# A change to a kernel

A Trainium2 kernel in raw Bass. Each change is traced through the code before it is run; then its result is given, and at the end why.

## The inputs

From the reference program:

~~~python
D_MODEL = 1024
BATCH = 1
SEQ = 2048
DEPTH = 2
DEC_BATCH = 1
DEC_SEQ = 64
PAST_LEN = 1024
CHUNK = 64
Q_BLOCK = 128
EPS = 1e-6
ROPE_BASE = 10000.0
MLA_HEADS = 8
QK_NOPE = 64
QK_ROPE = 32
V_HEAD = 64
Q_LORA = 384
KV_LORA = 256
M_HEADS = 4
M_DK = 64
M_DV = 128
G_HEADS = 8
G_DK = 128
G_DV = 128
CONV_W = 4
MIX_A = MLA_HEADS * V_HEAD + M_HEADS * M_DV
MIX_C = G_HEADS * G_DV
G_CONV_CH = 2 * G_HEADS * G_DK + G_HEADS * G_DV
IN_A_SIZES = (Q_LORA, KV_LORA, QK_ROPE, M_HEADS * M_DK, M_HEADS * M_DK, M_HEADS * M_DV,
              M_HEADS, M_HEADS, M_HEADS * M_DV, MIX_A)
IN_C_SIZES = (G_CONV_CH, G_HEADS, G_HEADS, MIX_C)
IN_A_DIM = sum(IN_A_SIZES)
IN_C_DIM = sum(IN_C_SIZES)
kernel_name = 'hybrid_mla_mlstm_gdn_stream_step'
~~~

The reference program's inputs, by name, type and shape:

~~~text
x_prompt: float32 [1, 2048, 1024]
x_sample: float32 [1, 64, 1024]
c_prompt: float32 [1, 1024]
c_sample: float32 [1, 1024]
cache_kv_latent: float32 [1, 1024, 256]
cache_k_rope: float32 [1, 1024, 32]
state_mlstm_C: float32 [1, 4, 64, 128]
state_mlstm_n: float32 [1, 4, 64]
state_mlstm_m: float32 [1, 4]
state_gdn_S: float32 [1, 8, 128, 128]
state_gdn_conv: float32 [1, 3, 3072]
a_w_ada: float32 [1024, 3072]
a_b_ada: float32 [3072]
a_g_norm: float32 [1024]
a_w_in: float32 [1024, 3240]
a_g_q_a: float32 [384]
a_w_q_b: float32 [384, 8, 96]
a_g_kv_a: float32 [256]
a_w_kv_b: float32 [256, 8, 128]
a_b_i: float32 [4]
a_b_f: float32 [4]
a_g_out: float32 [4, 128]
a_w_out: float32 [1024, 1024]
c_w_ada: float32 [1024, 3072]
c_b_ada: float32 [3072]
c_g_norm: float32 [1024]
c_w_in: float32 [1024, 4112]
c_w_conv: float32 [4, 3072]
c_a_log: float32 [8]
c_dt_bias: float32 [8]
c_g_out: float32 [128]
c_w_out: float32 [1024, 1024]
g_final: float32 [1024]
~~~

## The kernel

This version passes the check below. Parts that the changes do not touch are left out, as marked.

~~~python
from contextlib import ExitStack
import concourse.bass as bass
from concourse import mybir
F32 = mybir.dt.float32
ALU = mybir.AluOpType
ACT = mybir.ActivationFunctionType
AXX = mybir.AxisListType.X
P = 128
D = 1024
SEQ = 2048
DEC = 64
PAST = 1024
KD = D // P
NT = SEQ // P
NP = PAST // P
TS = NT
EPS = 1e-6
H, DN, DR, DV = 8, 64, 32, 64
DQ = DN + DR
QL, KVL = 384, 256
MH, MK, MV = 4, 64, 128
GH, GD, GC = 8, 128, 3072
# ... lines 23 to 30 left out
def rows(t):
    return DEC if isinstance(t, int) and t == TS else P
class Chain:
    def __init__(self, eng, sem, per_round=0):
        self.eng, self.sem, self.n, self.base, self.k = eng, sem, per_round, 0, 0
# ... lines 36 to 38 left out
    def link(self, ins):
        self.k += 1
        ins.then_inc(self.sem, 1)
        self.eng.wait_ge(self.sem, self.base + self.k)
# ... lines 43 to 52 left out
class Modulation:
    def __init__(self, nc, ctx, K, pre):
        self.nc, self.K = nc, K
        self.w = [ctx.enter_context(nc.sbuf_tensor(f"{pre}wada{j}", [P, KD, D], F32)) for j in range(2)]
        self.row = ctx.enter_context(nc.sbuf_tensor(pre + "mod_row", [2, 2 * D], F32))
# ... lines 58 to 66 left out
    def rows(self, pe, j):
        nc = self.nc
        pe.wait_ge(self.w_in[j], 16)
        for q in (2 * j, 2 * j + 1):
            if q >= 2:
                pe.wait_ge(self.row_out, q - 1)
            for k in range(KD):
                mm = nc.tensor.matmul(self.ps_row[q % 2][0:2, :], self.K["silu_c"][:, k:16:KD],
                                      self.w[j][:, k, q % 2 * 512:(q % 2 + 1) * 512],
                                      start=(k == 0), stop=(k == KD - 1))
            mm.then_inc(self.row_done, 1)
    def turn(self, pe):
# ... lines 79 to 89 left out
        nc, K, ch, mt = self.nc, self.K, Chain(dve, self.own), self.mt
# ... lines 91 to 95 left out
        ch.link(nc.vector.tensor_tensor(K["scale"][:, 0, :, :], mt[:, 8:16, :],
                                        K["cols"][:, 40:48].unsqueeze(2).broadcast_to([P, 8, 2]), ALU.mult))
class Past:
    def __init__(self, nc, ctx, K):
        self.nc, self.K = nc, K
        def sb(name, shape):
            return ctx.enter_context(nc.sbuf_tensor("b_" + name, shape, F32))
# ... lines 103 to 107 left out
        self.kT = sb("kT", [DQ, H, PAST])
        self.v = sb("v", [P, NP, H * DV])
        self.pst, self.psv, self.psk = (ctx.enter_context(nc.psum_tensor(f"b_ps{i}", [P, 512], F32)) for i in range(3))
# ... lines 111 to 148 left out
    def vector(self, dve, t):
        nc, kT, psk = self.nc, self.kT, self.psk
# ... lines 151 to 162 left out
        def sb(name, shape):
            return ctx.enter_context(nc.sbuf_tensor(name, shape, F32))
# ... lines 165 to 267 left out
        for dst, c0 in ((wk, 0), (wv, DN)):
            sp.dma_start(dst[:, k, :].rearrange("p (h d) -> p h d", d=DN),
                         w[k * P:(k + 1) * P, :, c0:c0 + DN]).then_inc(loaded, 16)
def project_a(nc, io, sc, K):
    with ExitStack() as ctx:
        def sb(name, shape):
            return ctx.enter_context(nc.sbuf_tensor("a_" + name, shape, F32))
        def sem(name):
            return nc.alloc_semaphore("a_" + name)
# ... lines 277 to 292 left out
        qT = sb("qT", [DQ, H, P])
        kT = sb("kT", [DQ, H, P])
# ... lines 295 to 298 left out
        CA, CC = D // NT, 3 * D // NT
# ... lines 300 to 303 left out
        bank = [ctx.enter_context(nc.psum_tensor(f"a_bank{i}", [P, 512], F32)) for i in range(4)]
# ... lines 305 to 393 left out
        def _(pe):
# ... lines 395 to 401 left out
            def claim(name, t):
                b, c = slot(name, t)
                if later(c - 1):
                    pe.wait_ge(freed[b], c - 1)
                return bank[b], filled[b]
            def proj(t, u, name, c0, w):
                n = rows(t)
                o, done = claim(name, t)
# ... lines 410 to 417 left out
            def body(t, u, i, nxt):
# ... lines 419 to 443 left out
                for half in range(2):
                    o, done = claim(f"q{half}", t)
# ... lines 446 to 449 left out
                o, done = claim("v", t)
# ... lines 451 to 454 left out
                o, done = claim("kT", t)
# ... lines 456 to 463 left out
                for half in range(2):
                    o, done = claim(f"qT{half}", t)
# ... lines 466 to 469 left out
                if n == P:
                    o, done = claim("ada", t)
# ... lines 472 to 478 left out
        def _(act):
# ... lines 480 to 496 left out
            def take(name, t):
                b, c = slot(name, t)
                act.wait_ge(filled[b], c)
                return bank[b], freed[b]
            square_x(0, 0, 0)
            turned_x(0, 0)
            def body(t, u, i, nxt):
# ... lines 504 to 507 left out
                for name, src, width, col in (("qa", qa, QL, 0), ("ckr", ckr, KVL, 1)):
                    b, c = slot(name, t)
                    act.wait_ge(freed[b], c)
                    ins = nc.scalar.activation(junk[:n, 0:width], src[:n, 0:width], ACT.Square,
                                               scale=float(width) ** -0.5, accum_out=ls[:n, col:col + 1])
# ... lines 513 to 530 left out
                for half in range(2):
                    o, free = take(f"q{half}", t)
                    nc.scalar.activation(qf[:n, half * 4:half * 4 + 4, :],
                                         o[:n, 0:384].rearrange("p (h d) -> p h d", d=DQ), ACT.Copy,
                                         scale=float(DQ) ** -0.5).then_inc(free, 1)
# ... lines 536 to 550 left out
                act.dma_start(sc["qT"][:, :, bass.ds(t * P, n)], qT[:, :, :n]).then_inc(st_q, 16)
                act.wait_ge(kT_out, t + 1)
                act.dma_start(sc["kT"][:, :, bass.ds(t * P, n)], kT[:, :, :n]).then_inc(st_k, 16)
            tile_rounds(act, body)
        @block.vector
        def _(dve):
            ch = Chain(dve, dve_own, 14)
            def scale_x(t, u):
                n = rows(t)
                dve.wait_ge(x_squared, t + 1)
                nc.vector.tensor_scalar(xs[:n, 1:2], xs[:n, 0:1], EPS, None, ALU.add).then_inc(x_mean, 1)
# ... lines 562 to 565 left out
            def take(name, t):
                b, c = slot(name, t)
                dve.wait_ge(filled[b], c)
                return bank[b], freed[b]
            scale_x(0, 0)
            def body(t, u, i, nxt):
# ... lines 572 to 582 left out
                nc.vector.tensor_scalar(ls[:n, 2:4], ls[:n, 0:2], EPS, None, ALU.add).then_inc(lat_mean, 1)
# ... lines 584 to 588 left out
                nc.vector.tensor_tensor(K["mif"][:n, bass.ds(t, 1), :].rearrange("p a g -> p (a g)"),
                                        o[:n, 0:8], K["b_if"][:n, :], ALU.add).then_inc(free, 1)
# ... lines 591 to 621 left out
                nc.vector.tensor_tensor(x2, rt[:n, 2], rt[:n, 3], ALU.add).then_inc(roped, 1)
# ... lines 623 to 627 left out
                nc.vector.tensor_copy(kT[0:DN, 1:H:2, :n], o[DN:P]).then_inc(free, 1)
# ... lines 629 to 636 left out
                nc.vector.tensor_copy(kT[DN:DQ, :, :n],
                                      psp[1][:DR, 256:256 + n].unsqueeze(1).broadcast_to([DR, H, n])).then_inc(kT_out, 1)
                if n == P:
                    o, free = take("ada", t)
                    dve.wait_ge(ada_in[u], 64 * (i + 1))
                    nc.vector.tensor_tensor(b_ada[u][:, :], o[0:2, 0:CA + CC], b_ada[u][:, :], ALU.add).then_inc(free, 1)
            tile_rounds(dve, body)
def attend(nc, io, sc, K):
    with ExitStack() as ctx:
        def sb(name, shape):
            return ctx.enter_context(nc.sbuf_tensor("c_" + name, shape, F32))
        def sem(name):
            return nc.alloc_semaphore("c_" + name)
        HALF = 8
        kT = sb("kT", [DQ, H, SEQ + DEC])
# ... lines 652 to 657 left out
        sums = [sb(f"sums{u}", [P, H, 2]) for u in range(2)]
# ... lines 659 to 678 left out
        (m_init, m_init_in, m_qkv_in, m_abs, m_log, m_lf, m_sums, m_sums_out, m_w, m_wr, m_wr_out, m_pm, m_pend, m_pend_out,
         m_pmT, m_M, m_args, m_Mr, m_Mr_out) = (
            sem(n) for n in ("m_init", "m_init_in", "m_qkv_in", "m_abs", "m_log", "m_lf", "m_sums", "m_sums_out", "m_w", "m_wr",
                             "m_wr_out", "m_pm", "m_pend", "m_pend_out", "m_pmT", "m_M", "m_args", "m_Mr", "m_Mr_out"))
        lf, lt, cum, tot, w, M, prev, mend, pend, ex, wr, pm, Mr, zr, low, zero, negI = (
# ... lines 684 to 690 left out
        order = [TS] + list(range(NT))
        N = H * len(order)
        keys = {t: (PAST + DEC if t == TS else (t + 1) * P) for t in order}
        tiles = {t: -(-keys[t] // P) for t in order}
# ... lines 695 to 701 left out
        piece_no, group_no, place, before_at, mask_no, parts_no = {}, {}, {}, {}, {}, {}
# ... lines 703 to 728 left out
        def _(sp):
            def load_q(k):
                t = order[k]
                n = rows(t)
                if k >= 2:
                    sp.wait_ge(scored, piece_no[(k - 1) * H - 1, pieces[order[k - 2]] - 1])
                sp.dma_start(q[k % 2][:, :, :n], sc["qT"][:, :, t * P:t * P + n]).then_inc(q_in[k % 2], 16)
            def load_s_keys(h):
                sp.dma_start(kT[:, h, PAST:2 * PAST], sc["pkT"][:, h, :]).then_inc(s_keys_in[h], 16)
                sp.dma_start(kT[:, h, 2 * PAST:], sc["kT"][:, h, SEQ:SEQ + DEC]).then_inc(s_keys_in[h], 16)
            def load_group(g):
                sp.dma_start(kT[:, :, g * 512:(g + 1) * 512],
                             sc["kT"][:, :, g * 512:(g + 1) * 512]).then_inc(keys_in[g], 16)
# ... lines 742 to 764 left out
        def _(pool):
# ... lines 766 to 772 left out
            put(K["m_C0"][:, :, :], 0.0, 5)
            for u in range(M_RING):
# ... lines 775 to 782 stand in the diff
                    pool.wait_ge(o_out, k - 1)
                pool.dma_start(gt[k % 2][:n, :], sc["ym"][t * P:t * P + n, S_G:S_G + 512]).then_inc(gt_in[k % 2], 16)
                if k >= 1:
                    m = rows(order[k - 1])
                    r = order[k - 1] * P
                    pool.wait_ge(o_out, k)
                    pool.dma_start(sc["mix"][r:r + m, 0:512], o_sb[(k - 1) % 2][:m, :]).then_inc(stored[(k - 1) % 2], 16)
            pool.wait_ge(o_out, NT + 1)
# ... lines 791 to 797 stand in the diff
                t, h = head(s)
                n, k = rows(t), at(t)
                if t == TS:
                    pe.wait_ge(s_keys_in[h], 32)
                elif h == 0 and t % 4 == 0:
                    pe.wait_ge(keys_in[t // 4], 16)
                if h == 0:
                    pe.wait_ge(q_in[k % 2], 16 * (k // 2 + 1))
                for i in range(pieces[t]):
                    if before_at[s, i]:
                        pe.wait_ge(expd, before_at[s, i])
                    c0, c1 = i * HALF * P, min((i + 1) * HALF * P, keys[t])
                    for a in range(c0, c1, 512):
                        b = min(a + 512, c1)
                        o = place[s, i] * HALF * P + a - c0
                        mm = nc.tensor.matmul(ps[:n, o:o + b - a], q[k % 2][:, h, :n],
                                              kT[:, h, col0[t] + a:col0[t] + b], start=True, stop=True)
                    mm.then_inc(scored, 1)
            def turn(s, g):
# ... lines 817 to 907 left out
        def _(act):
            def copy(out, src):
                return nc.scalar.activation(out, src, ACT.Copy)
            def gates(s):
                if s == 12:
                    act.wait_ge(m_abs, 1)
                    nc.scalar.activation(lt[:, :, :], lt[:, :, :], ACT.Exp, scale=-1.0).then_inc(m_log, 1)
# ... lines 915 to 919 left out
            for s in STEPS:
# ... lines 921 to 938 left out
                if s >= 11 and s == H * k + 11:
# ... lines 940 to 943 left out
                    nc.scalar.activation(oT[:, :, :n], pso[k % 2][:, :, :n], ACT.Copy).then_inc(oT_out, 1)
        @block.vector
        def _(dve):
            ch = Chain(dve, den_own)
            f, li = K["mif"][:, :, MH:], K["mif"][:, :, 0:MH]
            def gates(s):
# ... lines 950 to 963 left out
                if s == 22:
# ... lines 965 to 968 left out
                    nc.vector.tensor_tensor_scan(pm[:, :], zr[:, :], wr[:, :], low[:, :], ALU.add, ALU.max).then_inc(m_pm, 1)
                if s == 26:
# ... lines 971 to 974 left out
                    ch.link(nc.vector.tensor_tensor(lt[:, :, :], pend[:, :, :], tot[:, :, :], ALU.add))
                    for h in range(MH):
# ... lines 977 to 983 stand in the diff
                    nc.vector.tensor_tensor(flat(M), free_b[:, 0:COLS], flat(prev), ALU.max).then_inc(m_M, 1)
                    dve.wait_ge(m_M, 1)
                    ch.link(nc.vector.tensor_tensor(pend[:, :, :], pend[:, :, :], prev[:, :, :], ALU.max))
                    ch.link(nc.vector.tensor_tensor(ex[:, :, 0:4], prev[:, :, :], M[:, :, :], ALU.subtract))
                    ch.link(nc.vector.tensor_tensor(ex[:, :, 4:8], w[:, :, :], pend[:, :, :], ALU.subtract))
                    ch.link(nc.vector.tensor_tensor(ex[:, :, 8:12], prev[:, :, :], pend[:, :, :], ALU.subtract))
                    nc.vector.scalar_tensor_tensor(ex[:, :, 12:16], M[:, :, :], -1.0, cum[:, :, :], ALU.mult,
# ... lines 991 to 994 left out
            for s in STEPS:
                gates(s)
                if s < N:
                    t, h = head(s)
                    n = rows(t)
                    for i in range(pieces[t]):
# ... lines 1001 to 1003 left out
                        if t != TS and i == pieces[t] - 1:
                            d = o + c1 - c0 - P
                            nc.vector.tensor_tensor(ps[:, d:d + P], ps[:, d:d + P], diag, ALU.add).then_inc(masked, 1)
# ... lines 1007 to 1036 left out
def mlstm(nc, io, sc, K):
    with ExitStack() as ctx:
        def sb(name, shape):
            return ctx.enter_context(nc.sbuf_tensor("m_" + name, shape, F32))
        def sem(name):
            return nc.alloc_semaphore("m_" + name)
        TILES = NT + 1
        COLS = TILES * MH
        RING = M_RING
        w_out = sb("w_out", [P, KD, D])
        gate = sb("gate", [P, 2, D])
        g2, mix, x = ([sb(f"{n}{u}", [P, w]) for u in range(RING)] for n, w in (("g2", MH * MV), ("mix", D), ("x", D)))
        qk, vx = ([K[f"m_{n}{u}"] for u in range(RING)] for n in ("qk", "vx"))
        xo = [sb(f"xo{u}", [P, D]) for u in range(2)]
# ... lines 1051 to 1059 stand in the diff
        hm = sb("hm", [P, MH, MV])
        hq = sb("hq", [P, MH, MV])
        ms = sb("ms", [P, 3 * MH])
        mixT = sb("mixT", [P, KD, P])
        bank = [ctx.enter_context(nc.psum_tensor(f"m_bank{i}", [P, 512], F32)) for i in range(8)]
        filled = [sem(f"filled{b}") for b in range(8)]
        freed = [sem(f"freed{b}") for b in range(8)]
        (w_in, own, e_ready, qw_ready, kw_ready, h_mean, h_rstd, h_ready, x1_ready, out_stored) = (
            sem(n) for n in ("w_in", "own", "e_ready", "qw_ready", "kw_ready", "h_mean", "h_rstd", "h_ready", "x1_ready",
                             "out_stored"))
        x1_stored = [sem(f"x1_stored{u}") for u in range(2)]
# ... lines 1071 to 1083 stand in the diff
            order += [(n, t) for n in ("mixT0", "mixT1") if now]
        count, fills = {}, [0] * 8
        for name, t in order:
            fills[BANK[name]] += 1
            count[name, t] = fills[BANK[name]]
        def claim(pe, name, t):
            b = BANK[name]
            if count[name, t] > 1:
                pe.wait_ge(freed[b], count[name, t] - 1)
            return bank[b], filled[b]
        def done(eng, name, t):
            eng.wait_ge(filled[BANK[name]], count[name, t])
        def take(eng, name, t):
            done(eng, name, t)
            return bank[BANK[name]], freed[BANK[name]]
        def used(eng, name, t):
            eng.wait_ge(freed[BANK[name]], count[name, t])
        def by_head(ap, n, width=P):
# ... lines 1102 to 1107 stand in the diff
            def load_rest(t):
                n, u = rows(t), t % RING
# ... lines 1110 to 1113 left out
            def store(t):
                n = rows(t)
                sp.wait_ge(x1_ready, t + 1)
# ... lines 1117 to 1127 stand in the diff
            for s in range(2):
                sp.dma_start(gate[:, s, :], sc["gate"][s, :].partition_broadcast(P)).then_inc(w_in, 16)
            load_rest(1)
# ... lines 1131 to 1137 stand in the diff
                    if t - 1 + RING < TILES:
                        load_rest(t - 1 + RING)
                if t == TS:
# ... lines 1141 to 1147 stand in the diff
        def _(pool):
            for t in range(TILES):
                n = rows(t)
                pool.wait_ge(h_mean, t + 1)
                nc.gpsimd.tensor_tensor(ms[:n, 8:12], ms[:n, 4:8], K["expo"][:n, 0:MH], ALU.pow).then_inc(h_rstd, 1)
        @block.tensor
        def _(pe):
# ... lines 1155 to 1157 left out
            def turn_qk(t):
                n, u = rows(t), t % RING
                loaded(t)
                o, fill = claim(pe, "turn", t)
                for k in range(4):
                    mm = nc.tensor.transpose(o[:, k * P:k * P + n], qk[u][:n, k * P:(k + 1) * P], ident[:n, :n])
                mm.then_inc(fill, 1)
            def maxima(t):
                n = rows(t)
                o, fill = claim(pe, "D", t)
                for h in range(MH):
                    c = t * MH + h
                    mm = nc.tensor.matmul(o[:n, h * P:h * P + n], negI[:, c:c + 1].broadcast_to([COLS, n]), Mr[:, :n],
                                          start=True, stop=True)
# ... lines 1172 to 1182 stand in the diff
                pe.wait_ge(qw_ready, t + 1)
                for h in range(MH // 2):
                    mm = nc.tensor.transpose(o[:, h * P:h * P + n],
                                             qw[t % 2][:n, 2 * h:2 * h + 2, :].rearrange("p h d -> p (h d)"), ident[:n, :n])
                mm.then_inc(fill, 1)
            def turn_mix(t):
                n, u = rows(t), t % RING
                pe.wait_ge(h_ready, t + 1)
                for half in range(2):
                    o, fill = claim(pe, f"mixT{half}", t)
# ... lines 1193 to 1195 left out
                    mm.then_inc(fill, 1)
            def project(t, half):
                n = rows(t)
                o, fill = claim(pe, f"y{half}", t)
                for part in range(2):
                    used(pe, f"mixT{part}", t)
                for k in range(KD):
                    mm = nc.tensor.matmul(o[:n, :], mixT[:, k, :n], w_out[:, k, half * 512:(half + 1) * 512],
                                          start=(k == 0), stop=(k == KD - 1))
# ... lines 1205 to 1232 stand in the diff
            turn_qk(1)
# ... lines 1234 to 1243 stand in the diff
                    turn_qw(t + 1)
                if t == 1:
# ... lines 1246 to 1249 left out
                turn_mix(t)
            project(TS, 0)
# ... lines 1252 to 1266 stand in the diff
                for h in range(MH):
                    ins = nc.scalar.activation(e[:n, h, :n], e[:n, h, :n], ACT.Exp, bias=w[:n, t, h:h + 1])
# ... lines 1269 to 1275 stand in the diff
                    done(act, "y1", t - 1)
                for half in range(2):
                    o, free = take(act, f"mixT{half}", t)
                    nc.scalar.activation(mixT[:, 4 * half:4 * half + 4, :n], by_head(o[:, :], n), ACT.Copy).then_inc(free, 1)
# ... lines 1280 to 1292 left out
        def _(dve):
            ch = Chain(dve, own)
            def mask(t):
                n = rows(t)
                o, free = take(dve, "D", t)
                ins = nc.vector.tensor_tensor(e[:n, :, :n], by_head(o[:n, :], n),
                                              negm[:n, :n].unsqueeze(1).broadcast_to([n, MH, n]), ALU.add)
                ins.then_inc(free, 1)
            def scaled(t):
                n, u = rows(t), t % RING
                if t >= RING:
                    dve.wait_ge(qkv_in[u], 32 * (t // RING))
# ... lines 1305 to 1321 stand in the diff
                o, free = take(dve, f"y{half}", t)
                if half == 0 and t >= 2:
                    dve.wait_ge(x1_stored[v], 16 * (t // 2))
                nc.vector.tensor_tensor(xo[v][:n, c], o[:n, :], gate[:n, s, c], ALU.mult).then_inc(free, 1)
                used(dve, f"y{half}", t)
                ins = nc.vector.tensor_tensor(xo[v][:n, c], xo[v][:n, c], x[u][:n, c], ALU.add)
                if half == 0:
                    ch.link(ins)
                else:
# ... lines 1331 to 1349 stand in the diff
            def gated(t):
                n, u = rows(t), t % RING
                dve.wait_ge(h_rstd, t + 1)
                ch.link(nc.vector.tensor_tensor(hm[:n, :, :], hm[:n, :, :],
                                                ms[:n, 8:12].unsqueeze(2).broadcast_to([n, MH, MV]), ALU.mult))
                dve.wait_ge(rest_in[u], 48 * (t // RING + 1))
                nc.vector.tensor_tensor(mix[u][:n, 512:], hm[:n, :, :].rearrange("p h v -> p (h v)"), g2[u][:n, :],
# ... lines 1357 to 1370 stand in the diff
            for t in range(TILES):
# ... lines 1372 to 1387 left out
def project_c(nc, io, sc, K):
    with ExitStack() as ctx:
        def sb(name, shape):
            return ctx.enter_context(nc.sbuf_tensor("d_" + name, shape, F32))
        def sem(name):
            return nc.alloc_semaphore("d_" + name)
# ... lines 1394 to 1412 left out
        bank = [ctx.enter_context(nc.psum_tensor(f"d_bank{i}", [P, 512], F32)) for i in range(3)]
# ... lines 1414 to 1442 left out
        def put_block(r, b):
            turn = Item("turn", r, b)
# ... lines 1445 to 1502 left out
        def _(sp):
            sp.dma_start(prow[:, :], io["state_gdn_conv"].rearrange("j (b p) -> (j b) p", p=P)).then_inc(past_in, 16)
            for s in range(2):
                sp.dma_start(mrow[16 * s:16 * s + 16, :], sc["ada"][s, 0:2 * D].rearrange("(b p) -> b p", p=P)).then_inc(past_in, 16)
# ... lines 1507 to 1511 left out
            for w in work:
# ... lines 1513 to 1519 left out
                if w.a < 2 * GH:
                    u = w.k % 2
                    sp.wait_ge(silu_done, w.k + 1)
                    dst = sc["g_qT" if w.a < GH else "g_kT"][t0:t0 + w.tiles, :, w.a % GH, 0:w.n]
                    sp.dma_start(dst.rearrange("j c n -> c j n"),
                                 sl[u][:, 0:w.w].rearrange("c (j n) -> c j n", n=w.n)).then_inc(st_s[u], 16)
                if w.a >= GH:
                    u = w.v % 2
                    sp.wait_ge(turned_out[u], w.v // 2 + 1)
                    dst = sc["qkv"][t0 * P:t0 * P + w.w, w.a * P:(w.a + 1) * P]
                    sp.dma_start(dst.rearrange("(j p) c -> p j c", p=w.n), ts[u][:w.n, 0:w.tiles, :]).then_inc(st_t[u], 16)
# ... lines 1531 to 1609 left out
        def _(act):
            last = len(parts) - 1
# ... lines 1612 to 1620 left out
            for w in work:
# ... lines 1622 to 1633 left out
                elif w.kind == "x":
# ... lines 1635 to 1637 left out
                    for k in range(KD):
                        if k % 4 == 0:
                            act.wait_ge(xT_done, 2 * w.k + 1 + k // 4)
                        ins = nc.scalar.activation(hT[w.r % 2][:, k, w.a * P:w.a * P + n], pst[k // 4][:, k % 4, :n],
                                                   ACT.Identity, bias=K["shift"][:, 1, k, s:s + 1],
                                                   scale=K["scale"][:, 1, k, s:s + 1])
# ... lines 1644 to 1682 left out
        def _(dve):
# ... lines 1684 to 1688 left out
            nc.vector.scalar_tensor_tensor(K["scale"][:, 1, :, :], mt[:, 8:16, :], 1.0,
                                           K["cols"][:, 75:83].unsqueeze(2).broadcast_to([P, 8, 2]), ALU.add, ALU.mult).then_inc(mod_set, 1)
            nc.vector.tensor_copy(past[SAMPLE][:, :, :], psc[:, 0:3 * NB].rearrange("p (j b) -> p j b", b=NB)).then_inc(past_set, 1)
            dve.wait_ge(wconv_half, 1)
            for w in work:
# ... lines 1694 to 1699 left out
                elif w.kind == "block":
# ... lines 1701 to 1714 left out
                    if w.k >= 2:
                        last = turns[w.k - 2]
# ... lines 1717 to 1732 left out
class Solver:
    SQ, NB = 32, 4
    def __init__(self, nc, ctx, pre, batches, bufs):
        self.nc, self.pre, self.batches = nc, pre, batches
        flat = self.SQ * self.SQ + self.SQ
        def sb(name, shape):
            return ctx.enter_context(nc.sbuf_tensor(pre + name, shape, F32))
# ... lines 1740 to 1765 left out
    def turn(self, act, k):
# ... lines 1767 to 1773 left out
        self.ch = Chain(dve, self.own)
# ... lines 1775 to 1779 left out
    def contract(self, n, out, left, right, i, c, j, last=None):
# ... lines 1781 to 1825 left out
    for name, dst, places in (("g_TTd", TT, ((0, 0), (1, 1), (2, 2), (3, 3))), ("g_T", Tc, ((0, 0), (1, 1), (2, 0)))):
# ... lines 1827 to 1832 left out
def local(nc, io, sc, K):
    with ExitStack() as ctx:
        def sb(name, shape):
            return ctx.enter_context(nc.sbuf_tensor("l_" + name, shape, F32))
        def sem(name):
            return nc.alloc_semaphore("l_" + name)
        GR = range(2)
        TILES = NT + 1
        LOADS = 3
        kT, qT = ([sb(f"{n}{v}", [P, GH, P]) for v in range(LOADS)] for n in ("kT", "qT"))
        M, aT, nA, sq = ([sb(f"{n}{u}", [P, GH, P]) for u in range(2)] for n in ("M", "aT", "nA", "sq"))
# ... lines 1844 to 1850 left out
        bank = [ctx.enter_context(nc.psum_tensor(f"l_bank{i}", [P, 512], F32)) for i in range(8)]
# ... lines 1852 to 1855 left out
        kT_in, qT_in = ([sem(f"{n}_in{v}") for v in range(LOADS)] for n in ("kT", "qT"))
# ... lines 1857 to 1859 left out
        order = [("sums", 0)]
# ... lines 1861 to 1863 left out
        use = {key: k for k, key in enumerate(order)}
        def claim(pe, name, i):
            k = use[name, i]
            if k >= 8:
                pe.wait_ge(freed[k % 8], k // 8)
            return bank[k % 8], filled[k % 8]
        def done(eng, name, i):
            k = use[name, i]
            eng.wait_ge(filled[k % 8], k // 8 + 1)
        def take(eng, name, i):
            done(eng, name, i)
            return bank[use[name, i] % 8], freed[use[name, i] % 8]
        def used(eng, name, i):
            k = use[name, i]
            eng.wait_ge(freed[k % 8], k // 8 + 1)
# ... lines 1879 to 1941 left out
        def _(pe):
            def products(name, t, left, right):
                o, fill = claim(pe, name, t)
# ... lines 1945 to 1948 left out
            def decays(t):
                for c in GR:
                    o, fill = claim(pe, f"E{c}", t)
# ... lines 1952 to 1955 left out
            def lengths(t):
                o, fill = claim(pe, "qq", t)
# ... lines 1958 to 1962 left out
            o, fill = claim(pe, "sums", 0)
# ... lines 1964 to 2077 left out
def recur(nc, io, sc, K):
    with ExitStack() as ctx:
        def sb(name, shape):
            return ctx.enter_context(nc.sbuf_tensor("r_" + name, shape, F32))
        def sem(name):
            return nc.alloc_semaphore("r_" + name)
        GR = range(2)
        TILES = NT + 1
        w_out, gate, g_fin = K["w_next"], K["gate_next"], K["g_fin"]
        qT, aT, z = ([sb(f"{n}{u}", [P, GH, P]) for u in range(2)] for n in ("qT", "aT", "z"))
        kT, TT, Tc, nA = K["n_kT"], K["n_TT"], K["n_Tc"], K["n_nA"]
# ... lines 2089 to 2103 left out
        bank = [ctx.enter_context(nc.psum_tensor(f"r_bank{i}", [P, 512], F32)) for i in range(8)]
# ... lines 2105 to 2107 left out
            [sem(f"{n}_in{u}") for u in range(2)] for n in ("kT", "qT", "lv", "aT", "kv", "z", "x"))
# ... lines 2109 to 2115 left out
        BANK = {"KS0": 0, "U0": 0, "KS1": 1, "U1": 1, "QS0": 2, "AU0": 2, "QS1": 3, "AU1": 3, "dS0": 4, "dS1": 5,
                "mixT0": 6, "y0": 6, "mixT1": 7, "y1": 7, "X32": 0, "T32": 5, "T10": 4, "X64": 1, "T64": 4}
        LEVELS = ("X32", "T32", "T10", "X64", "T64")
        PAIRS = ((0, 1), (2, 3))
        order = [(n, 0) for n in LEVELS]
        for t in range(TILES + 1):
            now, before = t < TILES, t > 0
# ... lines 2123 to 2131 left out
        def claim(pe, name, t):
            b = BANK[name]
            if count[name, t] > 1:
                pe.wait_ge(freed[b], count[name, t] - 1)
            return bank[b], filled[b]
        def take(eng, name, t):
            done(eng, name, t)
            return bank[BANK[name]], freed[BANK[name]]
        def done(eng, name, t):
            eng.wait_ge(filled[BANK[name]], count[name, t])
        def used(eng, name, t):
            eng.wait_ge(freed[BANK[name]], count[name, t])
# ... lines 2144 to 2162 left out
        def _(sp):
# ... lines 2164 to 2183 left out
            def store_y(t):
                n = rows(t)
                sp.wait_ge(y_ready, t + 1)
                dst = io["ys"] if t == TS else io["y"][t * P:(t + 1) * P, :]
# ... lines 2188 to 2344 left out
        def _(act):
            def evacuate(name, t, c, dst, n=P):
                o, free = take(act, f"{name}{c}", t)
                nc.scalar.activation(dst[:, heads(c), :n], view(o)[:, :, :n], ACT.Copy).then_inc(free, 1)
# ... lines 2349 to 2362 left out
            def join32(t):
                o, free = take(act, "T10", t)
                nc.scalar.activation(Tc[t % 2][quarter(1), :, 0:32], narrow(o)[quarter(1)], ACT.Copy).then_inc(free, 1)
            def couple64(t):
# ... lines 2367 to 2369 left out
                nc.scalar.activation(X64[64:128, :, :], view(o, 64)[64:128], ACT.Copy).then_inc(free, 1)
            def join64(t):
                o, free = take(act, "T64", t)
                nc.scalar.activation(TT[t % 2][0:64, :, 64:128], view(o, 64)[0:64], ACT.Copy).then_inc(free, 1)
# ... lines 2374 to 2377 left out
            for t in range(TILES):
# ... lines 2379 to 2392 left out
                for h in range(GH):
                    sq = nc.scalar.activation(mix[:, h, :], o_sb[:, h, :], ACT.Square, accum_out=ms[:, h:h + 1])
                sq.then_inc(squared, 1)
# ... lines 2396 to 2448 left out
        def _(dve):
            def add_y(t, half):
# ... lines 2451 to 2457 left out
                nc.vector.tensor_tensor(x[u][:n, w], x[u][:n, w], yg[:n, w], ALU.add).then_inc(x2_ready, 1)
            def mean_x(t):
                dve.wait_ge(x2_squared, t + 1)
                nc.vector.tensor_scalar(fs[:, 1:2], fs[:, 0:1], EPS, None, ALU.add).then_inc(x2_mean, 1)
# ... lines 2462 to 2473 left out
            for t in range(TILES):
# ... lines 2475 to 2496 left out
                for c in GR:
                    o, free = take(dve, f"dS{c}", t)
                    dve.wait_ge(sd_ready, 2 * t + c + 1)
                    nc.vector.tensor_tensor(S[s][:, heads(c), :], Sd[:, heads(c), :], view(o), ALU.add).then_inc(free, 1)
                for c in GR:
                    o, free = take(dve, f"AU{c}", t)
                    used(dve, f"QS{c}", t)
                    nc.vector.tensor_tensor(o_sb[:, heads(c), :], o_sb[:, heads(c), :], view(o), ALU.add).then_inc(free, 1)
                dve.wait_ge(squared, t + 1)
                nc.vector.scalar_tensor_tensor(ms[:, GH:2 * GH], ms[:, 0:GH], 1.0 / GD, K["eq"][:, t, :],
                                               ALU.mult, ALU.add).then_inc(o_mean, 1)
# ... lines 2508 to 2534 left out
def build(nc, io):
# ... lines 2536 to 2538 left out
        io[name] = io[name][0]
    with ExitStack() as ctx:
# ... lines 2541 to 2551 left out
        K = {}
# ... lines 2553 to 2565 left out
        with ExitStack() as first:
            keep(first, {"cs": [P, T1, DR], "g_kv": [P, KVL], "g_mout": [P, MH * MV], "b_if": [P, 8], "mif": [P, T1, 8]})
            K["b_i"], K["b_f"] = K["b_if"][:, 0:4], K["b_if"][:, 4:8]
            for n in ("g_kv", "g_mout"):
                K[n] = K[n][:, :]
            run(setup, project_a)
# ... lines 2572 to 2578 stand in the diff
        keep(ctx, {"gg": [P, T1, GH], "sx": [P, T1, 3, GH], "nk": [P, T1, GH], "bk": [P, T1, GH], "eq": [P, T1, GH],
                   "w_next": [P, KD, D], "gate_next": [P, 2, D], "g_fin": [P, D], "S_sample": [P, GH, P]})
        for name, shape in (("TT", [P, GH, P]), ("Tc", [P, GH, 64]), ("nA", [P, GH, P]), ("kT", [P, GH, P]), ("kv", [P, 2, GH, P])):
# ... lines 2582 to 2599 left out
def kernel(**inputs):
# ... lines 2601 to 2604 left out
    arrays, io = {}, {}
    consts, cs = shape_tables()
    for name, a in [(n, inputs[n]) for n in INPUTS] + [("consts", consts), ("cos_sin", cs)]:
        a = _np.ascontiguousarray(a)
        arrays[f"in_{name}"] = a
        io[name] = nc.dram_tensor(f"in_{name}", a.shape, mybir.dt.from_np(a.dtype), kind="ExternalInput").ap()
    for name, shape in OUTPUTS:
        io[name] = nc.dram_tensor(f"out_{name}", shape, F32, kind="ExternalOutput").ap()
# ... lines 2613 to 2615 left out
~~~

## The check

Each version is built for the chip and then run in the instruction-level simulator with its race detector on. The run must end, and the outputs must be finite and agree with the reference within bounds. A version can fail by a data race, a semaphore race, a deadlock, NaN or inf, wrong values, a read of memory that it has not written, or a refusal by the build. The simulator fills memory that was never written with NaN and refuses most reads of bytes that still belong to an earlier tile.

## Change 1, to the kernel above

~~~diff
--- before.py
+++ after.py
@@ -775,8 +775,10 @@
                 put(K[f"m_vx{u}"][:, :, MV:], 1.0, 6 + u)
             with nc.allow_non_contiguous_dma(reason="normalisers, 256 values"):
                 pool.dma_start(prev[:, TS, :], io["state_mlstm_m"].rearrange("a h -> (a h)").partition_broadcast(P)).then_inc(m_init_in, 16)
-                pool.dma_start(K["m_C1"][:, :, 0:MV], io["state_mlstm_C"].rearrange("h k v -> k h v")).then_inc(m_init_in, 16)
-                pool.dma_start(K["m_C1"][:, :, MV:], io["state_mlstm_n"].rearrange("h k -> k h").unsqueeze(2)).then_inc(m_init_in, 16)
+                for b in range(2):
+                    half = slice(b * MK, (b + 1) * MK)
+                    pool.dma_start(K["m_C1"][half, :, 0:MV], io["state_mlstm_C"].rearrange("(a b) k v -> b k a v", b=2)[b]).then_inc(m_init_in, 16)
+                    pool.dma_start(K["m_C1"][half, :, MV:], io["state_mlstm_n"].rearrange("(a b) k -> b k a", b=2)[b].unsqueeze(2)).then_inc(m_init_in, 16)
             for k, t in enumerate(order):
                 n = rows(t)
                 if k >= 2:
@@ -791,7 +793,7 @@
             pool.dma_start(sc["mix"][SEQ - P:SEQ, 0:512], o_sb[NT % 2][:, :]).then_inc(stored[NT % 2], 16)
             for u in range(2):
                 pool.wait_ge(stored[u], 16 * ((NT + 2 - u) // 2))
-            pool.wait_ge(m_init_in, 48)
+            pool.wait_ge(m_init_in, 80)
         @block.tensor
         def _(pe):
             def scores(s):
@@ -977,7 +979,7 @@
                         ch.link(nc.vector.tensor_tensor_scan(mend[:, 0:NT, h], tot[:, 0:NT, h], lt[:, 0:NT, h], zero[:, :],
                                                              ALU.add, ALU.max))
                     ch.link(nc.vector.tensor_copy(prev[:, 1:NT, :], mend[:, 0:NT - 1, :]))
-                    dve.wait_ge(m_init_in, 48)
+                    dve.wait_ge(m_init_in, 80)
                     ch.link(nc.vector.tensor_tensor(mend[:, TS, :], prev[:, TS, :], tot[:, TS, :], ALU.add))
                     ch.link(nc.vector.tensor_tensor(mend[:, TS, :], mend[:, TS, :], lt[:, TS, :], ALU.max))
                     dve.wait_ge(m_pmT, 1)
@@ -1051,9 +1053,7 @@
         w, mend, ex, Mr, negI = (K["m_" + n] for n in ("w", "mend", "ex", "Mr", "negI"))
         e = sb("e", [P, MH, P])
         sq = sb("sq", [P, MH, P])
-        qT = sb("qT", [MK, MH, P])
-        kT = sb("kT", [MK, MH, P])
-        qwT = sb("qwT", [MK, MH, P])
+        qT, kT, qwT = (sb(n, [P, MH // 2, P]) for n in ("qT", "kT", "qwT"))
         qw, kw = ([sb(f"{n}{u}", [P, MH, MK]) for u in range(2)] for n in ("qw", "kw"))
         C = [K[f"m_C{s}"] for s in range(2)]
         dn = sb("dn", [P, 2 * MH])
@@ -1071,13 +1071,15 @@
         qkv_in = [sem(f"qkv_in{u}") for u in range(RING)]
         rest_in = [sem(f"rest_in{u}") for u in range(RING)]
         ident, negm = (K["consts"][:, CONST_NAMES.index(n), :] for n in ("ident", "neg"))
-        BANK = {"numA": 0, "qwT": 0, "numB": 1, "mixT0": 1, "CA": 2, "CB": 3, "y0": 4, "turn": 5, "y1": 5, "D": 6, "mixT1": 6,
-                "qk": 7}
-        order = [(n, 0) for n in ("turn", "qk", "D")] + [("turn", 1), ("qwT", 0)]
+        BANK = {"num0": 0, "qwT": 0, "num1": 1, "mixT0": 1, "C": 2, "qk1": 3, "y0": 4, "turn": 5, "y1": 5, "D": 6, "mixT1": 6,
+                "qk0": 7}
+        order = [(n, 0) for n in ("turn", "qk0", "qk1", "D")] + [("turn", 1), ("qwT", 0)]
         for t in range(TILES + 1):
             now, behind, ahead = t < TILES, t > 0, t + 1 < TILES
-            order += [(n, t) for n in ("numA", "numB", "CA", "CB") if now]
-            order += [(n, t + 1) for n in ("D", "qk") if ahead]
+            order += [(n, t) for n in ("num0", "num1") if now]
+            order += [(n, t + 1) for n in ("qk0", "qk1") if ahead]
+            order += [("C", t)] if now else []
+            order += [("D", t + 1)] if ahead else []
             order += [("turn", t + 2)] if t + 2 < TILES else []
             order += [("qwT", t + 1)] if ahead else []
             order += [("y0", t - 1), ("y1", t - 1)] if behind else []
@@ -1102,6 +1104,10 @@
             return ap.rearrange("p (h n) -> p h n", n=width)[:, :, :n]
         def which(t):
             return SAMPLE if t == TS else PROMPT
+        def place(h):
+            return slice(h % 2 * MK, h % 2 * MK + MK), h // 2
+        def values_of(o, n):
+            return o[:n, 0:2 * (MV + 1)].rearrange("p (h v) -> p h v", v=MV + 1)
         block = ctx.enter_context(nc.Block())
         @block.sync
         def _(sp):
@@ -1117,11 +1123,12 @@
                 sp.dma_start(sc["x1"][t * P:t * P + n, :], xo[t % 2][:n, :]).then_inc(x1_stored[t % 2], 16)
             def store_state(s):
                 pre, last = "ps"[s], (NT - 1, TS)[s]
-                for name in ("CA", "CB"):
-                    used(sp, name, last)
+                used(sp, "C", last)
                 with nc.allow_non_contiguous_dma(reason="normalisers and maxima, 256 values"):
-                    sp.dma_start(io[pre + "_C"].rearrange("h k v -> k h v"), C[s][:, :, 0:MV]).then_inc(out_stored, 16)
-                    sp.dma_start(io[pre + "_n"].rearrange("h k -> k h").unsqueeze(2), C[s][:, :, MV:]).then_inc(out_stored, 16)
+                    for b in range(2):
+                        half = slice(b * MK, (b + 1) * MK)
+                        sp.dma_start(io[pre + "_C"].rearrange("(a b) k v -> b k a v", b=2)[b], C[s][half, :, 0:MV]).then_inc(out_stored, 16)
+                        sp.dma_start(io[pre + "_n"].rearrange("(a b) k -> b k a", b=2)[b].unsqueeze(2), C[s][half, :, MV:]).then_inc(out_stored, 16)
                     sp.dma_start(io[pre + "_m"], mend[0:1, last, :]).then_inc(out_stored, 16)
             load_rest(0)
             sp.dma_start(w_out[:, :, :], io["a_w_out"].rearrange("(k p) n -> p k n", p=P)).then_inc(w_in, 16)
@@ -1131,7 +1138,7 @@
             load_rest(2)
             for t in range(TILES):
                 if t + RING < TILES:
-                    done(sp, "CB", t)
+                    done(sp, "C", t)
                     load_qkv(sp, sc, K, t + RING, qkv_in[t % RING])
                 if t >= 1:
                     store(t - 1)
@@ -1141,7 +1148,7 @@
                     store_state(PROMPT)
             store_state(SAMPLE)
             store(TS)
-            sp.wait_ge(out_stored, 16 * 6)
+            sp.wait_ge(out_stored, 16 * 10)
             for u in range(2):
                 sp.wait_ge(x1_stored[u], 16 * ((TILES + 1 - u) // 2))
         @block.gpsimd
@@ -1172,11 +1179,13 @@
                 mm.then_inc(fill, 1)
             def scores(t):
                 n = rows(t)
-                o, fill = claim(pe, "qk", t)
+                banks = [claim(pe, f"qk{b}", t) for b in range(2)]
                 used(pe, "turn", t)
                 for h in range(MH):
-                    mm = nc.tensor.matmul(o[:n, h * P:h * P + n], kT[:, h, :n], qT[:, h, :n], start=True, stop=True)
-                mm.then_inc(fill, 1)
+                    (half, a), (o, fill) = place(h), banks[h % 2]
+                    mm = nc.tensor.matmul(o[:n, a * P:a * P + n], kT[half, a, :n], qT[half, a, :n], start=True, stop=True)
+                    if a == 1:
+                        mm.then_inc(fill, 1)
             def turn_qw(t):
                 n = rows(t)
                 o, fill = claim(pe, "qwT", t)
@@ -1205,28 +1214,31 @@
                 mm.then_inc(fill, 1)
             def numerators(t):
                 n, u, s = rows(t), t % RING, which(t)
+                for b in range(2):
+                    used(pe, f"qk{b}", t)
+                banks = [claim(pe, f"num{b}", t) for b in range(2)]
+                for h in range(MH):
+                    a, o = h // 2, banks[h % 2][0]
+                    nc.tensor.matmul(o[:n, a * (MV + 1):(a + 1) * (MV + 1)], sq[:n, h, :n], vx[u][:n, h, :],
+                                     start=(a == 0), stop=False)
                 used(pe, "qwT", t)
-                used(pe, "qk", t)
                 if 0 < t < TS:
-                    used(pe, "CA", t - 1)
-                    used(pe, "CB", t - 1)
-                for half, name in enumerate(("numA", "numB")):
-                    o, fill = claim(pe, name, t)
-                    for h in range(2):
-                        c = slice(h * (MV + 1), (h + 1) * (MV + 1))
-                        nc.tensor.matmul(o[:n, c], sq[:n, 2 * half + h, :n], vx[u][:n, 2 * half + h, :], start=True, stop=False)
-                        mm = nc.tensor.matmul(o[:n, c], qwT[:, 2 * half + h, :n], C[s][:, 2 * half + h, :], start=False, stop=True)
-                    mm.then_inc(fill, 1)
+                    used(pe, "C", t - 1)
+                for h in range(MH):
+                    (half, a), (o, fill) = place(h), banks[h % 2]
+                    mm = nc.tensor.matmul(o[:n, a * (MV + 1):(a + 1) * (MV + 1)], qwT[half, a, :n], C[s][half, a, :],
+                                          start=False, stop=(a == 1))
+                    if a == 1:
+                        mm.then_inc(fill, 1)
             def updates(t):
                 n, u = rows(t), t % RING
                 pe.wait_ge(kw_ready, t + 1)
-                for half, name in enumerate(("CA", "CB")):
-                    o, fill = claim(pe, name, t)
-                    for h in range(2):
-                        c = slice(h * (MV + 1), (h + 1) * (MV + 1))
-                        mm = nc.tensor.matmul(o[0:MK, c], kw[t % 2][:n, 2 * half + h, :], vx[u][:n, 2 * half + h, :],
-                                              start=True, stop=True)
-                    mm.then_inc(fill, 1)
+                o, fill = claim(pe, "C", t)
+                for h in range(MH):
+                    half, a = place(h)
+                    mm = nc.tensor.matmul(o[half, a * (MV + 1):(a + 1) * (MV + 1)], kw[t % 2][:n, h, :], vx[u][:n, h, :],
+                                          start=True, stop=True)
+                mm.then_inc(fill, 1)
             turn_qk(0)
             scores(0)
             maxima(0)
@@ -1234,10 +1246,11 @@
             turn_qw(0)
             for t in range(TILES):
                 numerators(t)
+                if t + 1 < TILES:
+                    scores(t + 1)
                 updates(t)
                 if t + 1 < TILES:
                     maxima(t + 1)
-                    scores(t + 1)
                 if t + 2 < TILES:
                     turn_qk(t + 2)
                 if t + 1 < TILES:
@@ -1252,15 +1265,13 @@
             project(TS, 1)
         @block.scalar
         def _(act):
-            def split_heads(dst, o, n, scale=1.0):
-                nc.scalar.activation(dst[:, 0:MH:2, :n], by_head(o[0:MK, :], n), ACT.Copy, scale=scale)
-                return nc.scalar.activation(dst[:, 1:MH:2, :n], by_head(o[MK:P, :], n), ACT.Copy, scale=scale)
             def turned(t):
                 o, free = take(act, "turn", t)
+                n = rows(t)
                 if t >= 1:
-                    done(act, "qk", t - 1)
-                split_heads(qT, o[:, 0:2 * P], rows(t))
-                split_heads(kT, o[:, 2 * P:], rows(t), MK ** -0.5).then_inc(free, 1)
+                    done(act, "qk1", t - 1)
+                nc.scalar.activation(qT[:, :, :n], by_head(o[:, 0:2 * P], n), ACT.Copy)
+                nc.scalar.activation(kT[:, :, :n], by_head(o[:, 2 * P:], n), ACT.Copy, scale=MK ** -0.5).then_inc(free, 1)
             def weights(t):
                 n = rows(t)
                 used(act, "D", t)
@@ -1269,7 +1280,7 @@
                 ins.then_inc(e_ready, 1)
             def turned_qw(t):
                 o, free = take(act, "qwT", t)
-                split_heads(qwT, o[:, 0:2 * P], rows(t)).then_inc(free, 1)
+                nc.scalar.activation(qwT[:, :, :rows(t)], by_head(o[:, 0:2 * P], rows(t)), ACT.Copy).then_inc(free, 1)
             def turned_mix(t):
                 n = rows(t)
                 if t >= 1:
@@ -1305,17 +1316,19 @@
                 nc.vector.tensor_tensor(qw[t % 2][:n, :, :], qk[u][:n, 0:256].rearrange("p (h d) -> p h d", d=MK),
                                         ex[:n, t, 0:4].unsqueeze(2).broadcast_to([n, MH, MK]), ALU.mult).then_inc(qw_ready, 1)
                 if t >= 2:
-                    done(dve, "CB", t - 2)
+                    done(dve, "C", t - 2)
                 nc.vector.scalar_tensor_tensor(kw[t % 2][:n, :, :], qk[u][:n, 256:512].rearrange("p (h d) -> p h d", d=MK),
                                                MK ** -0.5, ex[:n, t, 4:8].unsqueeze(2).broadcast_to([n, MH, MK]),
                                                ALU.mult, ALU.mult).then_inc(kw_ready, 1)
             def weigh(t):
                 n = rows(t)
-                o, free = take(dve, "qk", t)
                 dve.wait_ge(e_ready, t + 1)
                 if t >= 1:
-                    done(dve, "numB", t - 1)
-                nc.vector.tensor_tensor(sq[:n, :, :n], by_head(o[:n, :], n), e[:n, :, :n], ALU.mult).then_inc(free, 1)
+                    done(dve, "num1", t - 1)
+                for b in range(2):
+                    o, free = take(dve, f"qk{b}", t)
+                    nc.vector.tensor_tensor(sq[:n, b:MH:2, :n], by_head(o[:n, 0:2 * P], n), e[:n, b:MH:2, :n],
+                                            ALU.mult).then_inc(free, 1)
             def residual(t, half):
                 n, u, s, v = rows(t), t % RING, which(t), t % 2
                 c = slice(half * 512, (half + 1) * 512)
@@ -1331,19 +1344,17 @@
                     ins.then_inc(x1_ready, 1)
             def heads(t):
                 n = rows(t)
-                num = [take(dve, name, t) for name in ("numA", "numB")]
-                for half in range(2):
-                    o = num[half][0][:n, 0:2 * (MV + 1)].rearrange("p (h v) -> p h v", v=MV + 1)
-                    ch.link(nc.vector.tensor_copy(dn[:n, 2 * half:2 * half + 2], o[:, :, MV]))
+                num = [take(dve, f"num{b}", t) for b in range(2)]
+                for b in range(2):
+                    ch.link(nc.vector.tensor_copy(dn[:n, b:MH:2], values_of(num[b][0], n)[:, :, MV]))
                 ch.link(nc.vector.scalar_tensor_tensor(dn[:n, 0:4], dn[:n, 0:4], -1.0, dn[:n, 0:4], ALU.mult, ALU.max))
                 ch.link(nc.vector.tensor_tensor(dn[:n, 0:4], dn[:n, 0:4], ex[:n, t, 12:16], ALU.max))
                 ch.link(nc.vector.reciprocal(dn[:n, 4:8], dn[:n, 0:4]))
-                for half, name in enumerate(("numA", "numB")):
-                    o, free = num[half]
-                    o = o[:n, 0:2 * (MV + 1)].rearrange("p (h v) -> p h v", v=MV + 1)[:, :, 0:MV]
-                    r = dn[:n, 4 + 2 * half:6 + 2 * half].unsqueeze(2).broadcast_to([n, 2, MV])
-                    nc.vector.tensor_tensor(hm[:n, 2 * half:2 * half + 2, :], o, r, ALU.mult).then_inc(free, 1)
-                    used(dve, name, t)
+                for b in range(2):
+                    o, free = num[b]
+                    r = dn[:n, MH + b:2 * MH:2].unsqueeze(2).broadcast_to([n, 2, MV])
+                    nc.vector.tensor_tensor(hm[:n, b:MH:2, :], values_of(o, n)[:, :, 0:MV], r, ALU.mult).then_inc(free, 1)
+                    used(dve, f"num{b}", t)
                 ch.link(nc.vector.tensor_tensor(hq[:n, :, :], hm[:n, :, :], hm[:n, :, :], ALU.mult))
                 ch.link(nc.vector.tensor_reduce(ms[:n, 0:4], hq[:n, :, :], AXX, ALU.add))
                 nc.vector.tensor_scalar(ms[:n, 4:8], ms[:n, 0:4], 1.0 / MV, EPS, ALU.mult, ALU.add).then_inc(h_mean, 1)
@@ -1357,14 +1368,14 @@
                                         ALU.mult).then_inc(h_ready, 1)
             def state(t):
                 s = which(t)
-                done(dve, "CB", t)
-                ch.link(nc.vector.tensor_tensor(C[s][:, :, :], C[s][:, :, :],
-                                                ex[0:MK, t, 8:12].unsqueeze(2).broadcast_to([MK, MH, MV + 1]), ALU.mult))
-                for half, name in enumerate(("CA", "CB")):
-                    o, free = take(dve, name, t)
-                    nc.vector.tensor_tensor(C[s][:, 2 * half:2 * half + 2, :], C[s][:, 2 * half:2 * half + 2, :],
-                                            o[0:MK, 0:2 * (MV + 1)].rearrange("p (h v) -> p h v", v=MV + 1), ALU.add).then_inc(free, 1)
-                    used(dve, name, t)
+                for b in range(2):
+                    done(dve, f"num{b}", t)
+                    half = place(b)[0]
+                    ch.link(nc.vector.tensor_tensor(C[s][half, :, :], C[s][half, :, :],
+                                                    ex[half, t, 8 + b:12:2].unsqueeze(2).broadcast_to([MK, 2, MV + 1]), ALU.mult))
+                o, free = take(dve, "C", t)
+                nc.vector.tensor_tensor(C[s][:, :, :], C[s][:, :, :], values_of(o, P), ALU.add).then_inc(free, 1)
+                used(dve, "C", t)
             scaled(0)
             mask(0)
             weigh(0)
@@ -2572,7 +2583,7 @@
             keep(first, {**{"m_" + n: [P, T1, MH] for n in ("lf", "lt", "cum", "tot", "w", "M", "prev", "mend", "pend")},
                          "m_ex": [P, T1, 16], **{"m_" + n: [T1 * MH, P] for n in ("wr", "pm", "Mr", "zr")},
                          "m_low": [T1 * MH, 1], "m_zero": [P, 1], "m_negI": [T1 * MH, T1 * MH],
-                         **{f"m_C{i}": [MK, MH, MV + 1] for i in range(2)},
+                         **{f"m_C{i}": [P, MH // 2, MV + 1] for i in range(2)},
                          **{f"m_qk{u}": [P, 512] for u in range(M_RING)}, **{f"m_vx{u}": [P, MH, MV + 1] for u in range(M_RING)}})
             run(attend, mlstm)
         run(project_c)
~~~

### Trace

1. The diff, hunk by hunk.
- Pool, attend: `m_C1` is loaded by four half-partition DMAs instead of two. The final wait and the DVE wait on `m_init_in` become 80.
- mlstm buffers: `qT`, `kT`, `qwT` become [128, 2, 128].
- `BANK`/`order`: num0 and qwT on 0, num1 and mixT0 on 1, C on 2, qk1 on 3, qk0 on 7. qk(t+1) now precedes C(t).
- `place` and `values_of` are new.
- SP: `store_state` does 5 DMAs, `out_stored` reaches 16*10, and the reload waits for "C".
- PE: `scores`, `numerators` and `updates` are rewritten, and `scores(t + 1)` moves before `updates(t)`.
- ACT: single copies replace `split_heads`.
- DVE: `scaled`, `weigh`, `heads` and `state` are rewritten.
- build: `m_C{i}` becomes [P, 2, 129].

2. Does `m_init_in` reach 80? One DMA for `prev`, then 2 × 2 for C and n: 5 × 16 = 80. Both waits ask for the full total, so no partial sum can satisfy them. Shapes: `"(a b) k v -> b k a v"`[b] gives [64, 2, 128] against `m_C1[half, :, 0:MV]`. The normaliser gives [64, 2, 1] against `MV:`. Both sit inside the non-contiguous permission. `put(K["m_C0"][:, :, :], 0.0, 5)` covers all 128 partitions of the new shape. Every byte of both C tiles has a writer.

3. Head layout. `turn_qw` transposes heads 2h, 2h+1 together into columns h*P, so head 2h is on partitions 0-63 and 2h+1 on 64-127. `place(h)` gives half h%2, slot h//2: head 3 is partitions 64-127, slot 1. `turn_qk` has q in blocks 0,1 and k in 2,3, and `o[:, 0:2 * P]`, `o[:, 2 * P:]` match. The state load puts head 2a+b in half b, slot a, the same layout, and the store inverts it.

4. Do claim counts follow issue order? Prologue: turn0, qk0/qk1(0), D0, turn1, qwT0. Round t on PE: num0, num1, qk(t+1), C(t), D(t+1), turn(t+2), qwT(t+1). The list gives the same. Bank 0: qwT(0)=1, num0(0)=2, qwT(1)=3, num0(1)=4. Claiming num0(0) waits freed[0]>=1, the ACT copy of qwT(0). Bank 1: num1(0)=1, mixT0(0)=2, num1(1)=3. Banks 2, 3 and 7 have one user each.

5. Can the moved `scores(t + 1)` close a cycle? It needs freed qk0/qk1(t), which `numerators(t)` already waited for, and turn(t+1) freed by ACT. The ACT loop is left out. However, bank 5 holds turn(t+2) and then y1(t-1) in the same round, so in round t≥1 ACT must already free turn(t+2) before PE projects y1(t-1). That puts turn(t+1) in the previous round. Turn(2) is issued in round 0 and its claim needs turn(1) freed. A loop body that turns t+2 leaves turn(1) to the prologue, as PE issues it there. `turned(t+1)` waits for qk1(t), issued a round earlier. No cycle in the printed lines.

6. `scores` operands: kT and qT both start at partition 0 or both at 64, K = 64. Row tiles 0 and 64 run concurrently, and the Trainium skill's PSUM page forbids two row tiles in one bank at once. Even heads write bank 7 and odd heads bank 3, so they are kept apart. The increment comes at a == 1, the last write of each bank. ACT waits `done(act, "qk1", t - 1)`, met by head 3; matmuls complete in program order, so earlier reads of qT are done too.

7. `numerators` accumulation. Bank 0: h=0 with start=True clears the bank's bits over the written quadrants. h=2 with start=False finds its columns clear and overwrites. The second loop adds for both. Bank 1 is alike. Is any start issued between a first and a second part? `start=False` throughout the second loop, so no. This is the single-first_mm idiom. Stop is set only on the last matmul of each bank, after which DVE reads. At t = TS, n = 64: quadrants 0 and 1 are written and cleared, and reads use :64.

8. Row tiles in `numerators`. For t < 16 the sq matmuls use 128 rows, so they overlap either half. At TS the sq matmuls have K = 64 on row tile 0 and write bank 1 for h=1,3. The later qwT h=1 matmul uses row tile 64 and also writes bank 1. Between them come h=0 on row tile 0 and, unless already met, the qwT wait. Could sq h=3's tail overlap it? The intervening h=0 must stream behind sq h=3 on the same rows, and the qwT wait was already forced by the claim, so it gives no separation. A brief overlap on silicon is not fully excluded. It occurs on one tile only, and on the same queue with in-order completion. It stays a residual doubt.

9. `updates`: outputs on partitions 0-63 and 64-127 of bank 2, the same input rows. Different column tiles may share a bank. Each output is a single start=True product, so bit clearing harms nothing. h=2 clears bits of h=0's columns, data kept. Columns reach 258 of 512.

10. `state`. Scaling half b waits for num{b}(t), whose increment follows both reads of that half. ex is read at the same start partition as C, with columns 8,10 for b=0 and 9,11 for b=1. Are ex partitions 64-127 valid? The printed writes `ex[:, :, 8:12]` cover P from `prev` and `pend`; `prev[:, TS, :]` is broadcast. The sources of `tot` and `pend` are left out; per-row use of the other ex columns requires full rows for prompt tiles. The add covers 128 partitions, all written by `updates`. Both scalings are linked before it. `numerators(t)` waits used C(t-1) for 0 < t < 16; t = 0 and TS use C tiles with no earlier update.

11. `weigh`: sq[:n, b:4:2] gets [n, 2, n] from bank 7 or 3. It waits for num1(t-1), filled last, before overwriting sq. PE waits for both qk frees before reading sq. In `heads`, dn[b:4:2] and dn[4+b:8:2] pair 0,2 with 4,6 and 1,3 with 5,7. Copies are linked, and both hm writes are waited for before `hq`.

12. Reuse. kw slot t%2 waits C(t-2). The qkv reload waits C(t), after `updates(t)` read vx; turn_qk(t) comes earlier in PE's order and the scaled reads through kw_ready. qwT(t+1) on ACT waits a transpose issued after `numerators(t)`.

13. Stores. `used(sp, "C", last)` covers the single final add: counts 16 for prompt, 17 for sample. DMAs: 5 + 5 = 10, matching 160. SBUF use shrinks or stays level.

14. Weighing. No definite fault was found. The riskiest new access is the shared accumulation in banks 0 and 1, closed by `start=(a == 0)` on the first write only. The next risk is the half scaling of C, closed by `done(dve, f"num{b}", t)`. Left over are the TS row tiles in bank 1 and the omitted ACT and DVE loops. The forecast is a pass.

Verdict before the run: it passes the check (chance of passing: 80 in 100).

### Result

The version failed with a data race.

~~~text
PsumBankConflict: PSUM bank conflict (core 0): PE WRITE(m_bank1) and the earlier PE WRITE(m_bank1) both use PSUM bank 1, partitions 0-31, and nothing orders them: the earlier instruction is PE instruction #5556 and engine PE is only synchronized with PE instructions through #5548. PSUM collision: two Tensor Engine matmuls from different row tiles (stationary operands at SBUF partitions 0 and 64, tiling mode 64x64) write the same PSUM bank quadrant (partitions 0-63 and 0-63) without ordering. The PE array runs different row tiles of one tiling mode concurrently; on trn2 this is NRT error 1004 (PSUM_COLLISION) at 4 or more fp32 columns per matmul and silently wrong sums at 1-2 columns.
Prior Instruction I-10282 :  PE Matmult out=[dt.float32@m_bank1_set+129:[[512, 64], [1, 129]]] in=[dt.float32@k_m_vx1_set+387:[[516, 64], [1, 129]], dt.float32@m_sq_set+384:[[512, 64], [1, 64]]] start_tensor_calc=False stop_tensor_calc=False tile_size=(64, 64) tile_position=(0, 0) 
Current Instruction I-10285 :  PE Matmult out=[dt.float32@m_bank1_set:[[512, 64], [1, 129]]] in=[dt.float32@k_m_C1_set+16512:[[258, 64], [1, 129]], dt.float32@m_qwT_set+16384:[[256, 64], [1, 64]]] start_tensor_calc=False stop_tensor_calc=False tile_size=(64, 64) tile_position=(64, 0) 
~~~

## Trying a fix

Step 8 found this as its residual doubt: prior I-10282 is `sq` head 3 on row tile 0, current I-10285 is `qwT` head 1 on row tile 64, both writing `m_bank1` at TS. Queue order is insufficient; PE must wait for the `sq` matmuls' completion.

~~~diff
--- before.py
+++ after.py
@@ -1072,4 +1072,5 @@
         rest_in = [sem(f"rest_in{u}") for u in range(RING)]
         ident, negm = (K["consts"][:, CONST_NAMES.index(n), :] for n in ("ident", "neg"))
+        lead_done = sem("lead_done")
         BANK = {"num0": 0, "qwT": 0, "num1": 1, "mixT0": 1, "C": 2, "qk1": 3, "y0": 4, "turn": 5, "y1": 5, "D": 6, "mixT1": 6,
                 "qk0": 7}
@@ -1220,6 +1221,9 @@
                 for h in range(MH):
                     a, o = h // 2, banks[h % 2][0]
-                    nc.tensor.matmul(o[:n, a * (MV + 1):(a + 1) * (MV + 1)], sq[:n, h, :n], vx[u][:n, h, :],
-                                     start=(a == 0), stop=False)
+                    mm = nc.tensor.matmul(o[:n, a * (MV + 1):(a + 1) * (MV + 1)], sq[:n, h, :n], vx[u][:n, h, :],
+                                          start=(a == 0), stop=False)
+                if t == TS:
+                    mm.then_inc(lead_done, 1)
+                    pe.wait_ge(lead_done, 1)
                 used(pe, "qwT", t)
                 if 0 < t < TS:
~~~

At TS the last `sq` matmul, head 3, raises `lead_done` on completion, and matmuls complete in program order, so the wait covers head 1 as well. Only then do the `qwT` matmuls on row tile 64 reach bank 1. One increment meets one wait, so no deadlock arises. The remaining risks are one more semaphore in a budget partly left out, and wrong values that the collision hid. Neither looks likely, so a pass is expected. Chance of passing: 88 in 100.

The patched version passed the check.

The pass confirms that the wait on `lead_done` orders the two writes for the detector and that no second fault stood behind them in this check; the patched version was not run on a chip. The patch cures the fault and keeps the packed layout. The wait also holds the carried matmul of head 0, which needed none: it writes bank 0, from row tile 0 like the `sq` matmuls.

## Why change 1 failed

The deciding rule is in the message and in the Trainium skill's PSUM page: different row tiles of one tiling mode may not write one bank × quadrant at once, with error 1004 at 4 or more fp32 columns. Here there are 129, so a chip can raise that error (not run). Before the change `qwT` was `[MK, MH, P]`, so every carried stationary started at partition 0, the same row tile as the intra matmuls of the short tile.

The trace in hindsight. Step 8 found the exact pair, then let it go: "It stays a residual doubt", after noting "the same queue with in-order completion". Completion order does not prevent two matmuls from being in flight together. The same rule had been applied in step 6, where the even and odd heads' banks "are kept apart".

The intervening head 0 matmul was offered as a partial separator because it streams on row tile 0. Program order of starts does not make a matmul on row tile 64 wait until earlier writes from row tile 0 have landed, since row tiles run concurrently.

Step 8 also rightly said that the qwT wait "gives no separation". The wait for "C" is skipped at TS, and where it stands it does not wait for the same tile's `sq` matmuls, so no semaphore ordered the pair. The missing order should have been reported as certain, since the short tile always runs. Step 14's "No definite fault was found" contradicts it. Step 7 called the accumulation the single-first_mm idiom, which governs the written-bits only and says nothing of row tiles.

To carry over. When a change moves a stationary operand to another row tile, list for each PSUM bank every matmul with its start partition and row count, including the short last tile. Two matmuls from different row tiles of one tiling mode that write the same quadrants of one bank need a wait on the first one's completion or an explicit drain before the second, or separate banks. Queue order is not enough, even with other matmuls between them.
